# A change to a kernel

A Trainium2 kernel in raw Bass. Each change is traced through the code before it is run; then its result is given, and at the end why.

## The inputs

From the reference program:

~~~python
D_MODEL = 1024
BATCH = 1
SEQ = 256
DEPTH = 2
HEAD_DIM = 64
MIX_WIDTH = D_MODEL
N_HEADS_A = (MIX_WIDTH // 2) // (2 * HEAD_DIM)
DV_A = 2 * HEAD_DIM
N_HEADS_B = (MIX_WIDTH // 2) // HEAD_DIM
DILATED_PATTERNS = ((128, 1), (512, 4), (2048, 16))
N_HEADS_C = (MIX_WIDTH // 2) // HEAD_DIM
MOBA_BLOCK = 256
MOBA_TOPK = 3
MOBA_Q_CHUNK = 16
N_HEADS_D = (MIX_WIDTH // 2) // HEAD_DIM
FORGET_BIAS_INIT = 4.0
Q_BLOCK = 128
NUM_BUCKETS = 32
MAX_DISTANCE = 128
N_BIAS_HEADS = max(N_HEADS_A + N_HEADS_B, N_HEADS_C)
D_FF = -(-8 * D_MODEL // (3 * 256)) * 256
LN_EPS = 1e-5
DEEPNORM_ALPHA = (2 * DEPTH) ** 0.25
DEEPNORM_BETA = (8 * DEPTH) ** -0.25
ATTN_SCALE = HEAD_DIM ** -0.5
AB_SIZES = [N_HEADS_A * 2 * HEAD_DIM, N_HEADS_A * 2 * HEAD_DIM, N_HEADS_A * DV_A,
            N_HEADS_B * HEAD_DIM, N_HEADS_B * HEAD_DIM, N_HEADS_B * HEAD_DIM]
CD_SIZES = [N_HEADS_C * HEAD_DIM] * 3 + [N_HEADS_D * HEAD_DIM] * 3 + [N_HEADS_D]
IN_AB = sum(AB_SIZES)
def setup_inputs(seed=0):
    out = dict(first_inputs(seed))
    for name, value in second_inputs(seed + 1).items():
        if name != "x":
            out[name + "_2"] = value
    return out
def setup_inputs(seed=0):
    import zlib
    import numpy as np
    out = dict(_drawn_inputs(seed))
    spreads = {}
    factors = {'b_ada': 2.987,
     'diff_subln_g': 8.0,
     'forget_b': 24.696,
     'ssd_conv_b_2': 3.359,
     's5_a_re_2': 64.0,
     's5_b_re_2': 2.892,
     's5_b_im_2': 2.887,
     's5_c_re_2': 2.883,
     's5_c_im_2': 2.886,
     's5_b_glu_2': 8.0,
     'attn_q_norm_2': 8.0,
     'attn_k_norm_2': 8.0,
     'attn_rel_bias_2': 8.0,
     'pool_scale_2': 3.12}
    for name, (base, spread) in spreads.items():
        noise = np.random.default_rng([zlib.crc32(name.encode()), seed]).standard_normal(out[name].shape)
        drawn = base * np.exp(spread * noise) if base else spread * noise
        out[name] = jnp.asarray(drawn.astype(out[name].dtype))
    for name, factor in factors.items():
        out[name] = (out[name] * factor).astype(out[name].dtype)
    return out
~~~

## The kernel

This version passes the check below. Parts that the changes do not touch are left out, as marked.

~~~python
from contextlib import ExitStack
import numpy as np
import concourse.bass as bass
from concourse import mybir
F32 = mybir.dt.float32
F32R = mybir.dt.float32r
BF16 = mybir.dt.bfloat16
ACT = mybir.ActivationFunctionType
ALU = mybir.AluOpType
AX = mybir.AxisListType
P = 128
T = 256
TT = T // P
D = 1024
KC = D // P
# ... lines 16 to 38 left out
TR = {n: i for i, n in enumerate(["ab", "o_ab", "ff0", "cd", "o_cd", "ff1", "f1a", "even", "o_even", "f2a", "f1b",
# ... lines 40 to 42 left out
LO0 = USED0 = EVAC0 = 3
C_FF1, C_MIX, C_FF2, C_CONVB, C_CONVW, C_SSDN, C_GLUB, C_PSCALE, C_S5D, C_SUBLN, C_QN, C_KN = (
    0, 16, 32, 48, 56, 88, 92, 96, 100, 104, 105, 106)
NCOL = 107
# ... lines 47 to 61 left out
    add = np.stack([causal] * 4 + [dilated] * 8 + [causal] * 8).astype(np.float32)
# ... lines 63 to 68 left out
def build_program(nc, a, out):
    ctx = ExitStack()
    with ctx:
# ... lines 72 to 75 left out
        bank = [ctx.enter_context(nc.psum_tensor(f"bank{i}", [P, 512], F32)) for i in range(8)]
# ... lines 77 to 80 left out
        t32 = sb("t32", [P, KC, T])
        hH = sb("hH", [P, KC, T], F32R)
        hL = sb("hL", [P, KC, T], F32R)
        mix = sb("mix", [P, 10368])
# ... lines 85 to 87 left out
        ident = sb("ident", [P, P])
        ones = sb("ones", [P, P])
        zeros = sb("zeros", [P, 640], BF16)
        cols = sb("cols", [P, NCOL])
        colC = sb("colC", [P, 48])
        adaC = sb("adaC", [P, 2, 32])
        lower = sb("lower", [P, P])
        upper = sb("upper", [P, P])
        silc = sb("silc", [P, KC])
# ... lines 97 to 103 left out
        rowR = sb("rowR", [P, T])
# ... lines 105 to 113 left out
        qT = carve(mix, 0, KC, T)
        kT = carve(mix, 2048, KC, T)
        v = carve(mix, 4096, TT, D)
        bias = carve(mix, 6144, 12, T)
        sW = carve(mix, 9216, 2, 384)
        sil = carve(mix, 0, TT, UC)
        act = carve(mix, 512, TT, UC)
        tF = carve(mix, 1024, KC, T)
        ada_raw = carve(late, 0, 2, KC * 512)
# ... lines 123 to 129 stand in the diff
              "odd": (carve(late, 4096, 512), carve(late, 4608, 256))}
        late_acc = [carve(mix, at, 512) for at in (3072, 3584, 8192, 8704)]
        ada_b = carve(late, 9216, 2, 512)
        first_b = gate1[:].rearrange("p a (b c) -> p (a b) c", c=512)
        raw_full = [sem(f"raw_full{i}") for i in range(RING)]
        ada_full = [sem(f"ada_full{i}") for i in range(2)]
        hi_ready, lo_ready, unit_used = sem("hi_ready"), sem("lo_ready"), sem("unit_used")
        proj_evac = sem("proj_evac")
        ada_step = [sem(f"ada_step{i}") for i in range(2)]
        ada_mm = [sem(f"ada_mm{i}") for i in range(2)]
        ada_out = [sem(f"ada_out{i}") for i in range(2)]
        nat_ready, tr_done, t32_ready, t32_odd, th_ready, tl_ready = (
            sem(s) for s in ("nat_ready", "tr_done", "t32_ready", "t32_odd", "th_ready", "tl_ready"))
# ... lines 143 to 151 left out
        setup_in, toep_out, toep_in, out_done = (sem(s) for s in ("setup_in", "toep_out", "toep_in", "out_done"))
        events = {}
        def ev(name):
            if name not in events:
                events[name] = sem("e_" + name)
            return events[name]
# ... lines 158 to 183 left out
        def toep_tile(row, heads):
            return bass.AP(toep, row * TOEP, [[1, P], [TOEP, heads], [1, T]])
# ... lines 186 to 192 left out
        PAIR0 = {"ab": 0, "cd": 8, "odd": 16}
        def copies(name, p):
            return {"ab": p if p <= 4 else 2 * p - 4, "cd": 12 + 2 * p, "odd": 28 + 2 * p}[name]
        def shared_values(name, p):
            return name == "ab" and p < 4
# ... lines 198 to 204 stand in the diff
        SUM_BANK = {n: (4, 5, 6, 7) if n in ("o_ab", "o_cd") else (0, 1, 4, 5) if n == "o_even" else (0, 1, 2, 3) for n in SUMS}
        O_BANK = (4, 5, 0, 1)
        BUSY = {"ff0": (5, 9), "cd": (2, 5), "ff1": (5, 9), "f1a": (2, 9), "even": (0, 6)}
        BUSY_BANK = {n: 4 if n in ("ff0", "ff1") else 0 for n in TR}
# ... lines 209 to 218 left out
        ones_col = ones[:, 0:1]
# ... lines 220 to 226 left out
        lam = carve(small, 64, 8)
# ... lines 228 to 231 left out
        neg_lam = small[:, 138:139]
# ... lines 233 to 240 left out
        SET = 6144
        rows = mix[0:NCOL, SET:SET + P]
# ... lines 243 to 486 left out
        def even_act(act_e, A, step, split_py, row_copy, upper_part):
# ... lines 488 to 490 left out
            def first_tap(k):
                act_e.wait_ge(proj_evac, u0 + k + 1 + EVAC0)
                for c in (2 * k, 2 * k + 1):
                    last = A(xbcT[:, c, :], xpad[:, c, 0:T], ACT.Identity, scale=cols[:, C_CONVW + c:C_CONVW + c + 1],
                             bias=cols[:, C_CONVB + c:C_CONVB + c + 1])
# ... lines 496 to 592 left out
        def even_dve(dve, step, split_py, lower_part):
            TTn, TS, STT = dve.tensor_tensor, dve.tensor_scalar, dve.scalar_tensor_tensor
# ... lines 595 to 843 left out
        def odd_act(act_e, A, step, split_py, row_copy, pair_probs, pair_copy, pair_out, pair_direct):
# ... lines 845 to 878 left out
            for g, c in enumerate((2, 3, 6, 7)):
                last = A(t32[:, c, :], bank[6 + g // 2][:, (g % 2) * T:(g % 2) * T + T], ACT.Copy,
                         scale=cols[:, C_PSCALE + g:C_PSCALE + g + 1])
# ... lines 882 to 905 left out
        def odd_dve(dve, step, split_py, pair_maxima, pair_normalise, lower_parked, lower_direct):
            TTn, TS = dve.tensor_tensor, dve.tensor_scalar
# ... lines 908 to 992 left out
        def _(sp):
            def unit(slot, n, src):
                sp.wait_ge(lo_ready, n + (LO0 - RING + 1))
                dst, half = raw[:, slot, :].rearrange("p (k c) -> p k c", k=src.shape[1]), src.shape[1] // 2
                for k in (0, half):
                    sp.dma_start(dst[:, k:k + half, :], src[:, k:k + half, :]).then_inc(raw_full[slot], 16)
# ... lines 999 to 1006 left out
            def straight(name, units, first=0):
                for u, src in enumerate(units[first:], first):
                    n = START[name] + u
                    unit(n % RING, n, src)
            def ffn(name):
                wg, g0, wu, u0, wd = ffn_w[name]
                n0 = START[name]
                def gate_up(slot, n, half, c0):
                    sp.wait_ge(lo_ready, n + (LO0 - RING + 1))
                    dst = raw[:, slot, :].rearrange("p (k c) -> p k c", c=2 * UC)
                    for at, w, first in ((0, wg, g0), (UC, wu, u0)):
                        src = w[D // 2 * half:D // 2 * half + D // 2, bass.ds(c0 + first, UC)].rearrange("(k p) c -> p k c", p=P)
                        sp.dma_start(dst[:, :, at:at + UC], src).then_inc(raw_full[slot], 16)
                gate_up(n0 % RING, n0, 0, 0)
                gate_up((n0 + 1) % RING, n0 + 1, 1, 0)
                with sp.Fori(1, FC - 1) as i:
                    n = i * 3 + (n0 - 1)
                    gate_up((n0 + 2) % RING, n, 0, i * UC)
                    gate_up((n0 + 3) % RING, n + 1, 1, i * UC)
                    unit((n0 + 4) % RING, n + 2, row_unit(wd, i * UC - UC))
                gate_up((n0 + 29) % RING, n0 + 29, 0, FF - UC)
# ... lines 1028 to 1053 stand in the diff
            straight("o_cd", [row_unit(o_w["o_cd"], UC * u) for u in range(4)])
            ffn("ff1")
            ffn("f1a")
            straight("even", [col_unit(a["even_w_in_2"][0], c) for c in EVEN_COLS])
            straight("o_even", [row_unit(o_w["o_even"], UC * u) for u in range(4)])
            ffn("f2a")
            ffn("f1b")
            straight("odd", [col_unit(a["odd_w_in_2"][0], c) for c in ODD_COLS])
            straight("o_odd", [row_unit(o_w["o_odd"], UC * u) for u in (2, 3, 0, 1)])
            ffn("f2b")
            for n, (tt, h) in enumerate(((0, 0), (0, 1), (1, 0), (1, 1))):
                c = slice(512 * h, 512 * h + 512)
                sp.wait_ge(ev("x_final"), n + 1)
                sp.dma_start(out[0][P * tt:P * tt + P, c], x[:, tt, c]).then_inc(out_done, 16)
            sp.wait_ge(out_done, 64)
        @block.gpsimd
        def _(pool):
# ... lines 1071 to 1073 left out
            def ada(l, slot, c0, used):
                pool.wait_ge(ada_step[slot], used)
                pool.dma_start(ada_b[0:1, slot, :], a["b_ada"][l:l + 1, bass.ds(c0, 512)]).then_inc(ada_full[slot], 16)
                pool.dma_start(ada_raw[:, slot, :].rearrange("p (k c) -> p k c", k=KC),
                               a["w_ada"][l][:, bass.ds(c0, 512)].rearrange("(k p) c -> p k c", p=P))\
                    .then_inc(ada_full[slot], 16)
            def late_halves(l, c0, used):
                rows = ada_raw[:, 1, :].rearrange("p (k c) -> p k c", k=KC)
                src = a["w_ada"][l][:, bass.ds(c0, 512)].rearrange("(k p) c -> p k c", p=P)
                pool.wait_ge(ada_step[1], used + 44)
                pool.dma_start(ada_b[0:1, 1, :], a["b_ada"][l:l + 1, bass.ds(c0, 512)]).then_inc(ada_full[1], 16)
                pool.dma_start(rows[:, 0:KC // 2, :], src[:, 0:KC // 2, :]).then_inc(ada_full[1], 16)
                pool.wait_ge(ada_step[1], used + 48)
                pool.dma_start(rows[:, KC // 2:KC, :], src[:, KC // 2:KC, :]).then_inc(ev("late_half"), 16)
# ... lines 1088 to 1098 left out
            pool.wait_ge(ev("toep_rows"), 2)
            pool.dma_start(toep.ap()[0:20, :], toepA).then_inc(toep_out, 16)
# ... lines 1101 to 1110 stand in the diff
            ada(0, 1, 3584, 24)
            ada(0, 0, 2560, 24)
            ada(0, 1, 4096, 32)
# ... lines 1114 to 1118 left out
            def load_ln(l, n):
                pool.dma_start(lnv[:, 0, :], a["ln_g"][l, n:n + 1, :].to_broadcast([P, D])).then_inc(ln_loaded, 16)
                pool.dma_start(lnv[:, 1, :], a["ln_b"][l, n:n + 1, :].to_broadcast([P, D])).then_inc(ln_loaded, 16)
            for l in range(2):
                pool.wait_ge(nat_ready, 2 * TR[("o_ab", "o_cd")[l]] + 2)
# ... lines 1124 to 1126 left out
                if l == 0:
                    pool.dma_start(bias[:, 0:8, :], toep_tile(12, 8)).then_inc(toep_in, 16)
# ... lines 1129 to 1238 left out
        def _(act_e):
# ... lines 1240 to 1247 left out
            def split_py(n):
                split(n % RING, n, n // RING + 1)
            def ada_evac(slot, cnt, gdst=None, cdst=None, b=None):
                act_e.wait_ge(ada_mm[slot], cnt + 2)
                if gdst is not None:
                    A(gdst, bank[b or 7][:], ACT.Copy, bias=1.0).then_inc(ada_out[slot], 1)
                else:
                    A(cdst, bank[b or (0, 3)[slot]][:, 0:4], ACT.Copy).then_inc(ada_out[slot], 1)
            def upper_part(name, g):
                if name in T32_ODD and g % 2:
                    act_e.wait_ge(t32_odd, T32_ODD[name] + g // 2 + 1)
                else:
                    act_e.wait_ge(t32_ready, T32[name] + (g // 2 if name in T32_ODD else g) + 1)
                A(hH[:, 2 * g:2 * g + 2, :], t32[:, 2 * g:2 * g + 2, :], ACT.Copy).then_inc(th_ready, 1)
# ... lines 1262 to 1290 left out
            def transposed(name, scale=None, offset=0.0, groups=4, direct=False):
                for g in range(groups):
                    if not direct:
                        if g % 2 == 0:
                            act_e.wait_ge(tr_done, TRD[name] + g + 2)
                            for c in (2 * g + 2, 2 * g + 3):
                                last = A(t32[:, c, :], bank[TURN_BANK[name][1 + g]][:, (c % 2) * T:(c % 2) * T + T], ACT.Identity,
                                         scale=scale(c), bias=offset(c) if offset else 0.0)
                            last.then_inc(t32_odd, 1)
                        upper_part(name, g)
                        continue
                    act_e.wait_ge(tr_done, TRD[name] + g + 1)
                    order = backwards if name == "o_odd" else blocks
                    for c in (2 * g, 2 * g + 1):
                        last = A(blocks(hH[:, c, :]), order(bank[TURN_BANK[name][g]][:, (c % 2) * T:(c % 2) * T + T]), ACT.Copy,
                                 scale=scale(c) if scale else 1.0)
                    last.then_inc(th_ready, 1)
            def mixer(name, o, l):
# ... lines 1309 to 1319 left out
                def upper_turned(g):
                    act_e.wait_ge(tr_done, TRD[o] + g + 1)
                    for c in (2 * g, 2 * g + 1):
                        last = A(blocks(hH[:, c, :] if g else aH[:, c, :]), backwards(bank[O_BANK[g]][:, (c % 2) * T:(c % 2) * T + T]), ACT.Copy,
                                 scale=cols[:, C_SUBLN:C_SUBLN + 1])
# ... lines 1325 to 1501 left out
            def normed_piece(name, e, tt, half):
                g = 2 * tt + half
                act_e.wait_ge(tr_done, TRD[name] + g + 1)
                for k in range(4):
                    c = 4 * half + k
                    last = A(tF[:, c, tt * P:tt * P + P], bank[TURN_BANK[name][g]][:, k * P:k * P + P], ACT.Identity,
                             scale=lnS[:, e, c:c + 1], bias=lnS[:, e, 8 + c:9 + c])
# ... lines 1509 to 1529 left out
            def rms_pieces(name, early):
                for tt in range(TT):
                    square(name, tt)
                    for half in range(2):
                        act_e.wait_ge(t32_ready, T32[name] + 2 * tt + half + 1)
                        upper_piece(tt, half)
                    split_py(early if tt == 0 else START[name] + 2)
            def square(name, tt):
                if name == "f1a":
                    act_e.wait_ge(ev("x_done"), 7 + tt)
                else:
                    act_e.wait_ge(nat_ready, 2 * TR[name] + tt + 1)
                step(A(junk, x[:, tt, :], ACT.Square, scale=1.0 / 32.0, accum_out=xss[:, tt:tt + 1]))
                A(std[:, tt:tt + 1], xss[:, tt:tt + 1], ACT.Sqrt, bias=eps_rms).then_inc(ssq_ready, 1)
            def rms_turned(name, scale, direct):
                square(name, 0)
                split_py(START[name] + 1)
                transposed(name, scale, direct=direct)
                square(name, 1)
                split_py(START[name] + 2)
            def row_copy(name):
                act_e.wait_ge(row_mm, ROW[name] + 1)
                A(rowR[:], bank[7][:, T:2 * T], ACT.Copy).then_inc(row_ready, 1)
# ... lines 1553 to 1563 stand in the diff
                            (C_GLUB, a["s5_b_glu_2"]), (C_PSCALE, a["pool_scale_2"]), (C_SUBLN, a["diff_subln_g"])):
                n = int(np.prod(src.shape)) // P
                load(rows[at:at + n, :], src.rearrange("a (k p) -> (a k) p", p=P))
            load(rows[C_S5D:C_S5D + 4, :], a["s5_d_2"][0].rearrange("(m g) i -> m (g i)", m=4))
            for at, src in ((C_QN, a["attn_q_norm_2"]), (C_KN, a["attn_k_norm_2"])):
                load(rows[at:at + 1, 0:HD], src)
                load(rows[at:at + 1, HD:P], src)
            load(rowC[0:16, :], a["s5_a_re_2"][0].rearrange("(n g) p -> n (g p)", g=2))
            load(rowC[16:32, :], a["s5_a_im_2"][0].rearrange("(n g) p -> n (g p)", g=2))
# ... lines 1573 to 1590 stand in the diff
            for l, (p, o, f) in enumerate((("ab", "o_ab", "ff0"), ("cd", "o_cd", "ff1"))):
                joined = lambda at, e: (lambda c: lnS[:, e, at + c:at + c + 1])
# ... lines 1593 to 1598 left out
                if l == 0:
                    root(1, 0)
                    root(1, 1)
                    act_e.wait_ge(ada_mm[1], 15)
                    A(adaC[:, 1, 16:32], bank[1][:, 0:16], ACT.Copy).then_inc(ada_out[1], 1)
# ... lines 1604 to 1625 left out
        def _(dve):
            step = Chain(dve, v_step)
            TTn, TS, STT = dve.tensor_tensor, dve.tensor_scalar, dve.scalar_tensor_tensor
            def split(slot, n):
# ... lines 1630 to 1632 left out
                TTn(wL[:, slot, :], raw[:, slot, :], wH[:, slot, :].bitcast(F32), ALU.subtract).then_inc(lo_ready, 1)
            def split_py(n):
                split(n % RING, n)
            def split_quarters(n):
                dve.wait_ge(hi_ready, n + 1)
# ... lines 1638 to 1659 stand in the diff
                    dve.wait_ge(ada_mm[slot], cnt + 1)
                acc = ada_acc[:, slot, :]
                for k in range(lo, hi):
                    if (slot, cnt, k) == (1, 5, 4):
                        dve.wait_ge(ev("late_half"), 16)
                    if k:
                        dve.wait_ge(ada_step[slot], cnt * 8 + k)
                    STT(acc, ada_raw[:, slot, 512 * k:512 * k + 512], silc[:, k:k + 1], ada_b[:, slot, :] if k == 0 else acc,
                        ALU.mult, ALU.add).then_inc(ada_step[slot], 1)
            def late_half(b, half, held=None):
                if half:
                    dve.wait_ge(ev("late_half"), b * 16 + 32)
                else:
                    dve.wait_ge(ada_full[1], b * 32 + 160)
                    if held is None:
                        dve.wait_ge(ada_mm[1], b + 7)
                acc = ada_acc[:, 1, :] if held is None else held
                for k in range(4 * half, 4 * half + 4):
                    if k:
                        dve.wait_ge(ada_step[1], b * 8 + (48 + k))
                    STT(acc, ada_raw[:, 1, 512 * k:512 * k + 512], silc[:, k:k + 1], ada_b[:, 1, :] if k == 0 else acc,
                        ALU.mult, ALU.add).then_inc(ada_step[1], 1)
            def lower_part(r, g):
                dve.wait_ge(th_ready, 4 * r + g + 1)
                TTn(hL[:, 2 * g:2 * g + 2, :], t32[:, 2 * g:2 * g + 2, :], hH[:, 2 * g:2 * g + 2, :].bitcast(F32),
                    ALU.subtract).then_inc(tl_ready, 1)
            def transposed(name, scale=None, offset=None, whole=True, groups=4, direct=False):
                r, base = TR[name], TRD[name]
                if direct:
                    for g in range(groups):
                        dve.wait_ge(th_ready, 4 * r + g + 1)
                        for c in (2 * g, 2 * g + 1):
                            src, upper_c = bank[TURN_BANK[name][g]][:, (c % 2) * T:(c % 2) * T + T], hH[:, c, :].bitcast(F32)
                            if scale:
                                last = STT(hL[:, c, :], src, scale(c), upper_c, ALU.mult, ALU.subtract)
                            else:
                                last = TTn(blocks(hL[:, c, :]), backwards(src), blocks(upper_c), ALU.subtract)
                        last.then_inc(tl_ready, 1)
                    return
                if whole:
                    dve.wait_ge(tr_done, base + groups)
                for g in range(groups):
                    if g % 2 and groups == 4:
                        lower_part(r, g - 1)
                        continue
                    dve.wait_ge(tr_done, base + g + 1)
                    for c in (2 * g, 2 * g + 1):
                        src, dst = bank[TURN_BANK[name][g]][:, (c % 2) * T:(c % 2) * T + T], t32[:, c, :]
                        sc = scale(c) if scale else None
                        if offset:
                            last = TS(dst, src, sc, offset(c), ALU.mult, ALU.add)
                        elif sc is not None:
                            last = TS(dst, src, sc, None, ALU.mult)
                        else:
                            last = dve.tensor_copy(dst, src)
                    last.then_inc(t32_ready, 1)
                    if g:
                        lower_part(r, g - 1)
                lower_part(r, groups - 1)
            def pair_maxima(name, p, banks):
# ... lines 1720 to 1723 left out
                for m, (_, _, _, _, b, _) in enumerate(HEADS[name][2 * p:2 * p + 2]):
# ... lines 1725 to 1728 left out
                    for tt, (lo, hi, bb) in enumerate(((0, 128, b0), (128, 384, b1))):
                        last = dve.tensor_tensor_reduce(out=sW[:, m, lo:hi], in0=bank[banks[m]][:, lo:hi], in1=bb,
                                                        scale=-1.0, scalar=3.0e38, op0=ALU.add, op1=ALU.min,
# ... lines 1732 to 1751 left out
            def mixer(name, o, l):
# ... lines 1753 to 1763 left out
                def forget(s):
                    if s == 1:
# ... lines 1766 to 1769 left out
                        STT(F8[0], F8[1], -1.0, F8[1], ALU.mult, ALU.min).then_inc(ev("fd_abs"), 1)
# ... lines 1771 to 1777 left out
                    elif s == 4:
                        s5_angle()
                    elif s == 5:
                        dve.wait_ge(ev("forget_hi"), 1)
                        TTn(F8L[:, 0:128], F8[3][:, 0:128], F8H[:, 0:128].bitcast(F32), ALU.subtract)
                        TTn(F8L[:, 128:384], F8[3], F8H[:, 128:384].bitcast(F32), ALU.subtract).then_inc(ev("forget_lo"), 1)
                split_py(n0 + 3)
# ... lines 1785 to 1790 stand in the diff
                            split_py(n0 + 4)
                    else:
                        pair_normalise(name, p)
                    if l == 0 and s == 10:
                        sq = qT[:, 0:4, :].rearrange("p (a k) t -> p a (k t)", a=TT)
# ... lines 1796 to 1978 left out
            def rms_piece(name, tt, half, gain):
# ... lines 1980 to 1982 left out
                TTn(tF[:, c, t], bank[TURN_BANK[name][g]][:].rearrange("p (k t) -> p k t", k=4), by, ALU.mult).then_inc(t32_ready, 1)
            def rms_pieces(y, name, gain):
                residual_half(y, 0, 0)
                residual_half(y, 0, 1).then_inc(nat_ready, 1)
# ... lines 1987 to 1990 left out
                residual_half(y, 1, 1).then_inc(nat_ready, 1)
# ... lines 1992 to 2000 left out
            def row_scale(name, tt):
                dve.wait_ge(ssq_ready, 2 * RMS[name] + tt + 1)
                last = dve.reciprocal(rstd[:, tt:tt + 1], std[:, tt:tt + 1])
                if name in ROW:
                    step(last)
                    last = TS(diag[:, tt, :], ident[:], rstd[:, tt:tt + 1], None, ALU.mult)
                last.then_inc(diag_ready, 1)
            def rms_turned(name, scale, direct):
                transposed(name, scale, direct=direct, whole=False)
                split_py(START[name] + 1)
# ... lines 2011 to 2029 stand in the diff
            step(dve.memset(toepE[:, 383:384], 0.0))
            dve.tensor_copy(toepE[:, 128:383], relrow[:, 255:0:-1]).then_inc(ev("toep_rows"), 1)
            dve.tensor_tensor_reduce(out=lamrow[:, 0:64], in0=lamrow[:, 0:64], in1=lamrow[:, 64:128], scale=1.0,
# ... lines 2033 to 2045 stand in the diff
            dve.wait_ge(ev("cols_tr"), 1)
            dve.tensor_copy(lnC[:], bank[2][:, 176:240])
            dve.tensor_copy(colC[:], bank[2][:, 128:176]).then_inc(ev("cols_ready"), 1)
# ... lines 2049 to 2064 stand in the diff
            def s5_angle():
                dve.wait_ge(ev("s5_dt"), 1)
                step(TTn(th, dt, ai, ALU.mult))
                step(TS(t10, th, 1.0 / (2.0 * np.pi), ROUND_MAGIC, ALU.mult, ALU.add))
                step(TS(t10, t10, ROUND_MAGIC, None, ALU.subtract))
                step(STT(r, t10, -TWO_PI_PARTS[0], th, ALU.mult, ALU.add))
                step(STT(r, t10, -TWO_PI_PARTS[1], r, ALU.mult, ALU.add))
                step(STT(r, t10, -TWO_PI_PARTS[2], r, ALU.mult, ALU.add))
                step(TS(r, r, 3.1415925, -3.1415925, ALU.min, ALU.max))
                step(TTn(th, dt, ar, ALU.mult))
                dve.sem_inc(ev("s5_angle"), 1)
# ... lines 2076 to 2154 left out
        def _(pe):
# ... lines 2156 to 2185 left out
            def part(slot, n, dst, tokens, lo, hi, name=None):
                if lo == 0:
                    pe.wait_ge(lo_ready, n + (LO0 + 1))
                H, L = (w[:, slot, :].rearrange("p (k c) -> p k c", k=KC) for w in (wH, wL))
                for half, k in (by_pairs() if name else by_halves())[lo:hi]:
                    at, out_c = slice(half * P, half * P + P), slice(half * T, half * T + T)
                    if name and half == 0 and k % 2 == 0:
                        pe.wait_ge(tl_ready, 4 * TR[name] + k // 2 + 1)
                    if tokens:
                        pairs = ((hH[:, k, at], H[:, k, :]), (hH[:, k, at], L[:, k, :]), (hL[:, k, at], H[:, k, :]))
                    else:
                        pairs = ((H[:, k, at], hH[:, k, :]), (H[:, k, at], hL[:, k, :]), (L[:, k, at], hH[:, k, :]))
                    for i, (w, z) in enumerate(pairs):
                        last = mm(dst[:, out_c], w, z, start=opens(name, half, k, i), stop=(k == KC - 1 and i == 2), skip_group_check=True)
                if hi == 2 * KC:
                    last.then_inc(unit_used, 1)
# ... lines 2202 to 2228 left out
            def ada(l, slot, cnt, gate, b=None):
                pe.wait_ge(ada_step[slot], cnt * 8 + 8)
                pe.wait_ge(ada_out[slot], cnt + 1)
                acc = ada_acc[:, slot, :]
                if gate:
                    mm(bank[b or 7][:], ones[:], acc, start=True, stop=True).then_inc(ada_mm[slot], 1)
                else:
                    b = bank[b or (0 if slot == 0 else 3)]
                    for u in range(4):
                        last = mm(b[:, u:u + 1], acc[:, u * P:u * P + P], ones_col, start=True, stop=True)
                    last.then_inc(ada_mm[slot], 1)
            def keep_busy(b, count):
                for _ in range(count):
                    mm(bank[b][:], zeros[:, 0:128], zeros[:, 128:640], start=True, stop=True, skip_group_check=True)
# ... lines 2243 to 2257 left out
            def transposed(name):
                busy = BUSY[name] if name in BUSY else (0, 0)
                if name in ("ab", "cd"):
                    keep_busy(TURN_BANK[name][0], busy[0])
                    turn_tile(name, 0)
                if name == "cd":
                    held_columns()
                turn_tile(name, 1)
                keep_busy(BUSY_BANK[name], busy[1])
                if name == "cd":
                    pe.wait_ge(ada_out[1], 12)
# ... lines 2269 to 2332 left out
            def mixer(name, o, l):
                n0, u0, G0 = START[name], PROJ[name], PAIR0[name]
                def dense(lo, hi):
                    for u in range(12):
                        first, end = max(lo - 16 * u, 0), min(hi - 16 * u, 16)
                        if first >= end:
                            continue
                        if first == 0:
                            pe.wait_ge(proj_evac, u0 + u + EVAC0 - 2)
                        part((n0 + u) % RING, n0 + u, bank[4 + u % 3], u % 3 == 2, first, end, None if u else name)
# ... lines 2343 to 2356 left out
                def turn_o(g):
# ... lines 2358 to 2362 left out
                    last.then_inc(tr_done, 1)
                def out_half(u, tt, sides=(0, 1)):
                    n = n0 + 12 + u
                    if tt == 0:
                        pe.wait_ge(tl_ready, 4 * TR[o] + u + 1)
                        pe.wait_ge(lo_ready, n + (LO0 + 1))
                    high, low = (aH, aL) if l == 0 and u == 0 else (hH, hL)
                    if (l, u, tt) == (0, 0, 0):
                        rows_half(n % RING, high, low, 0, 0, True, False, o, (0,))
                        pe.wait_ge(tl_ready, 4 * TR[o] + 2)
                        sides = (1,)
                    last = rows_half(n % RING, high, low, 2 * u, tt, u == 0, u == 3, o, sides)
                    if tt == 1 and sides[-1] == 1:
# ... lines 2376 to 2387 stand in the diff
                        if p >= 1:
                            turn(p - 1)
                        scores(p)
                    elif p >= 1:
# ... lines 2392 to 2399 left out
                    if l == 0 and s in (6, 8, 11):
                        pe.wait_ge(ada_out[0 if s == 8 else 1], 5 if s == 11 else 4)
# ... lines 2402 to 2405 left out
                if l == 0:
                    pe.wait_ge(ada_out[0], 5)
                evacuated(11)
                out_half(0, 1)
                if l == 0:
                    ada_turn(*ADA_TURN[l][13], 2)
                    pe.wait_ge(ada_out[1], 6)
# ... lines 2413 to 2426 left out
            def ffn(name, after=None, with_ada=False):
# ... lines 2428 to 2557 left out
                rows_half(a_slot, aH, aL, 0, 1, False, False, None, (1,)).then_inc(unit_used, 1)
# ... lines 2559 to 2563 left out
                rows_half(b_slot, hH, hL, 0, 1, False, True, None, (1,)).then_inc(unit_used, 1)
# ... lines 2565 to 2572 left out
            def drive_weights(r):
# ... lines 2574 to 2578 left out
                for i in range(4):
                    f = 4 * r + i
                    last = pe.transpose(bank[7][:, i * P:i * P + P], SD[:, f // 16, f % 16, :], ident[:])
                last.then_inc(ev("sd_tr"), 1)
            def ada_late(b):
                pe.wait_ge(ada_step[1], b * 8 + 56)
                pe.wait_ge(ada_out[1], b + 7)
# ... lines 2586 to 2613 stand in the diff
                mixer(p, o, l)
                ffn(f, with_ada=(l == 0))
            for l, (f1, p, o, f2) in enumerate((("f1a", "even", "o_even", "f2a"), ("f1b", "odd", "o_odd", "f2b"))):
                ffn(f1, p)
                transposed(p)
                if l == 0:
                    even_pe(pe, mm, cols_unit, part, rows_half, rows_last, narrow, row_bc, keep_busy, turn_tile)
# ... lines 2621 to 2638 left out
~~~

## The check

Each version is built for the chip and then run in the instruction-level simulator with its race detector on. The run must end, and the outputs must be finite and agree with the reference within bounds. A version can fail by a data race, a semaphore race, a deadlock, NaN or inf, wrong values, a read of memory that it has not written, or a refusal by the build. The simulator fills memory that was never written with NaN and refuses most reads of bytes that still belong to an earlier tile. The race detector takes semaphore waits and drains, with what follows from them, as order. Queue order serves between TensorE's matmuls and transposes, except in the row-tile case below; on another engine it does not order a compute instruction's write after an earlier compute instruction's read, whatever the distance. It also counts as data races, when nothing orders them, two engines on one PSUM bank and 32-partition quadrant, reads included; two matmuls from different row tiles of one tiling mode into one bank and quadrant; and two Pool instructions in which different Q7 cores both read or both write the same 16 partitions, the cores being counted from each operand's start partition. A wait on an engine's compute instruction covers its earlier compute instructions. Most reads of SBUF or PSUM bytes last written under another tensor's name are refused, padding included.

## Change 1, to the kernel above

~~~diff
--- before.py
+++ after.py
@@ -123,7 +123,9 @@
         ada_acc = carve(late, 8192, 2, 512)
         first_raw = [[z.rearrange("p (k c) -> p k c", c=512) for z in halves] for halves in
                      ((ada_raw[:, 0, 0:2048], ada_raw[:, 0, 2048:4096]), (ada_raw[:, 1, 0:2048], ada_raw[:, 1, 2048:4096]),
-                      (mix[:, 0:2048], mix[:, 2048:4096]), (t32[:].rearrange("p k t -> p (k t)"), mix[:, 4096:6144]))]
+                      (mix[:, 0:2048], mix[:, 2048:4096]), (ada_raw[:, 0, 0:2048], ada_raw[:, 0, 2048:4096]))]
+        FIRST = (2, 0, 3, 1)
+        silz = rowR[:].rearrange("p (k m) -> p k m", m=32)
         lnv = carve(mix, 4096, 2, D)
         gate1 = sb("gate1", [P, 2, D])
         pW = {"ab": (gate1[:, 1, 0:512], gate1[:, 1, 512:768]), "cd": (carve(late, 4096, 512), carve(late, 4608, 256)),
@@ -198,7 +200,7 @@
         LEAD, STEPS = 36, 13
         PARKED = {"ab": {4: 2}, "cd": {p: p for p in range(5)}, "odd": {0: 0}}
         TURN_BANK = {n: (0, 1, 2, 3) if n in ("ff0", "ff1") else (2, 3, 6, 7) if n == "f2a" else (4, 6, 5, 7) if n in FFN
-                     else (4, 5, 6, 7) for n in TR}
+                     else (4, 5, 1, 7) if n == "ab" else (4, 5, 6, 7) for n in TR}
         GU_BANK, ACT_BANK = (4, 5), 6
         def gu_bank(name, i, tt):
             return 7 if name == "f1a" and isinstance(i, int) and (i, tt) == (1, 0) else GU_BANK[tt]
@@ -1028,26 +1030,23 @@
                 gate_up((n0 + 30) % RING, n0 + 30, 1, FF - UC)
                 unit((n0 + 31) % RING, n0 + 31, row_unit(wd, FF - 2 * UC))
                 unit((n0 + 32) % RING, n0 + 32, row_unit(wd, FF - UC))
-            def first_ada(b):
+            def first_piece(i):
                 for half in range(2):
-                    k, at = (2 if (b, half) == (0, 0) else 0), KC // 2 * half
-                    src = a["w_ada"][0][P * (at + k):P * at + D // 2, 512 * b:512 * b + 512]
-                    sp.dma_start(first_raw[b][half][:, k:KC // 2, :], src.rearrange("(k p) c -> p k c", p=P))\
-                        .then_inc(ev(f"ada_in{b}{half}"), 16)
-            def first_quarter():
-                src = a["w_ada"][0][0:2 * P, 0:512]
-                sp.dma_start(first_raw[0][0][:, 0:2, :], src.rearrange("(k p) c -> p k c", p=P)).then_inc(ev("ada_quarter"), 16)
+                    rows, c0 = D // 2 * half, 512 * FIRST[i]
+                    src = a["w_ada"][0][rows:rows + D // 2, c0:c0 + 512]
+                    sp.dma_start(first_raw[i][half], src.rearrange("(k p) c -> p k c", p=P)).then_inc(ev(f"ada_in{i % 3}{half}"), 16)
             sp.dma_start(rows_c, a["c"].rearrange("o (k p) -> (o k) p", p=P)).then_inc(ev("first_in"), 16)
             sp.dma_start(ident[:], a["k_ident"]).then_inc(ev("first_in"), 16)
-            first_quarter()
-            first_ada(0)
-            first_ada(1)
-            first_ada(2)
-            first_ada(3)
+            first_piece(0)
+            sp.dma_start(x[:], a["x"][0].rearrange("(a p) d -> p a d", p=P)).then_inc(ev("x_in"), 16)
             ab_units = [col_unit(a["w_in_ab"][0], 1536 * (u // 6) + 256 * (u // 3 % 2) + 512 * (u % 3)) for u in range(12)]
             straight("ab", ab_units[0:1])
-            sp.dma_start(x[:], a["x"][0].rearrange("(a p) d -> p a d", p=P)).then_inc(ev("x_in"), 16)
-            straight("ab", ab_units, 1)
+            first_piece(1)
+            straight("ab", ab_units[0:2], 1)
+            first_piece(2)
+            sp.wait_ge(ev("first_sum"), 1)
+            first_piece(3)
+            straight("ab", ab_units, 2)
             straight("o_ab", [row_unit(o_w["o_ab"], UC * u) for u in range(4)])
             ffn("ff0")
             qkv("cd", a["w_in_cd"][0])
@@ -1101,10 +1100,10 @@
             pool.dma_start(toep.ap()[20:28, :], toepE).then_inc(toep_out, 16)
             pool.wait_ge(toep_out, 32)
             pool.wait_ge(ev("cols_tr"), 1)
-            pool.wait_ge(ev("x_in"), 16)
-            pool.dma_start(bias[:, 0:12, :], toep_tile(0, 12)).then_inc(toep_in, 16)
-            pool.wait_ge(ada_step[1], 16)
             pool.wait_ge(raw_full[2], 32)
+            pool.dma_start(bias[:, 0:4, :], toep_tile(0, 4)).then_inc(toep_in, 16)
+            pool.dma_start(bias[:, 4:12, :], toep_tile(4, 8)).then_inc(ev("toep_more"), 16)
+            pool.wait_ge(ev("first_sum"), 4)
             ada(0, 1, 3072, 16)
             pool.wait_ge(unit_used, USED0 + 3)
             ada(0, 0, 2048, 16)
@@ -1553,11 +1552,13 @@
             def load(dst, src):
                 act_e.dma_start(dst, src).then_inc(ev("rows_in"), 16)
             act_e.wait_ge(ev("first_b_zero"), 1)
-            act_e.dma_start(first_b[0:1, 0, :], a["b_ada"][0:1, 0:512]).then_inc(ev("first_b0"), 16)
+            act_e.dma_start(first_b[0:1, 0, :], a["b_ada"][0:1, 0:512]).then_inc(ev("first_b"), 16)
             act_e.wait_ge(ev("first_b_zero"), 2)
             act_e.dma_start(first_b[0:1, 1:4, :].rearrange("p a c -> p (a c)"), a["b_ada"][0:1, 512:2048]).then_inc(ev("first_b"), 16)
             step(A(small[:, 139:140], eps_ln, ACT.Silu))
             act_e.wait_ge(ev("c_cols"), 1)
+            act_e.wait_ge(ev("consts"), 1)
+            A(silz[:, :, 0], bank[0][:, 0:8], ACT.Silu).then_inc(ev("silc"), 1)
             A(silc[:], bank[0][:, 0:8], ACT.Silu).then_inc(ev("silc"), 1)
             for at, src in ((C_FF1, a["ffn1_norm_2"]), (C_MIX, a["mix_norm_2"]), (C_FF2, a["ffn2_norm_2"]),
                             (C_CONVB, a["ssd_conv_b_2"]), (C_CONVW, a["ssd_conv_w_2"][0]), (C_SSDN, a["ssd_norm_2"]),
@@ -1573,18 +1574,30 @@
             load(rowL[0:32, :], a["ln_g"].rearrange("l n (k p) -> (l n k) p", p=P))
             load(rowL[32:64, :], a["ln_b"].rearrange("l n (k p) -> (l n k) p", p=P))
             load(dt2, a["s5_log_dt_2"][0].rearrange("(n g) -> n g", g=2))
-            def first_ada(b):
-                ada_evac(b % 2, b // 2, cdst=adaC[:, 0, 4 * b:4 * b + 4])
-            first_ada(0)
+            def first_out(i):
+                b = FIRST[i]
+                act_e.wait_ge(ev("first_cols"), i + 1)
+                A(adaC[:, 0, 4 * b:4 * b + 4], bank[0][:, 16 + 4 * i:20 + 4 * i], ACT.Copy, bias=1.0 if b >= 2 else 0.0)\
+                    .then_inc(ev("first_out"), 1)
+            def first_turned(h):
+                act_e.wait_ge(ev("first_out"), 2 * h + 2)
+                act_e.wait_ge(tr_done, 2 * h + 2)
+                for c in (4 * h + 2, 4 * h + 3):
+                    last = A(t32[:, c, :], bank[TURN_BANK["ab"][2 * h + 1]][:, (c % 2) * T:(c % 2) * T + T], ACT.Identity,
+                             scale=adaC[:, 0, 8 + c:9 + c], bias=adaC[:, 0, c:c + 1])
+                last.then_inc(t32_odd, 1)
+                upper_part("ab", 2 * h)
+                upper_part("ab", 2 * h + 1)
+            first_out(0)
+            split_py(0)
+            first_out(1)
+            first_turned(0)
+            split_py(1)
             act_e.wait_ge(ev("lam_part"), 1)
             A(lam[0:1, 2:4], lam[0:1, 0:2], ACT.Exp).then_inc(ev("lam_part"), 1)
-            first_ada(1)
-            first_ada(2)
-            split_py(0)
-            first_ada(3)
-            act_e.wait_ge(ev("scale_ready"), 1)
-            transposed("ab", lambda c: adaC[:, 0, 8 + c:9 + c], lambda c: adaC[:, 0, c:c + 1])
-            split_py(1)
+            first_out(2)
+            first_out(3)
+            first_turned(1)
             split_py(2)
             act_e.wait_ge(ev("cols_ready"), 2)
             e = 0
@@ -1638,22 +1651,15 @@
                 for half, done in enumerate((ev("lo_half"), lo_ready)):
                     at = slice(UNIT // 2 * half, UNIT // 2 * half + UNIT // 2)
                     TTn(wL[:, n % RING, at], raw[:, n % RING, at], wH[:, n % RING, at].bitcast(F32), ALU.subtract).then_inc(done, 1)
-            def ada(slot, cnt, first=None):
-                if first is None:
-                    dve.wait_ge(ada_full[slot], cnt * 32 - 32)
+            def ada(slot, cnt):
+                dve.wait_ge(ada_full[slot], cnt * 32 - 32)
                 dve.wait_ge(ada_mm[slot], cnt + 1)
                 acc = ada_acc[:, slot, :]
-                rows_b = ada_b[:, slot, :] if first is None else first_b[:, first, :]
                 for k in range(KC):
-                    if (first, k) == (0, 0):
-                        dve.wait_ge(ev("ada_quarter"), 16)
-                    elif first is not None and (first, k) in ((0, 2), (0, 4), (1, 0), (1, 4), (2, 0), (2, 4), (3, 0), (3, 4)):
-                        dve.wait_ge(ev(f"ada_in{first}{2 * k // KC}"), 16)
-                    src = ada_raw[:, slot, 512 * k:512 * k + 512] if first is None else first_raw[first][2 * k // KC][:, k % (KC // 2), :]
                     if k:
                         dve.wait_ge(ada_step[slot], cnt * 8 + k)
-                    STT(acc, src, silc[:, k:k + 1], rows_b if k == 0 else acc, ALU.mult, ALU.add)\
-                        .then_inc(ada_step[slot], 1)
+                    STT(acc, ada_raw[:, slot, 512 * k:512 * k + 512], silc[:, k:k + 1], ada_b[:, slot, :] if k == 0 else acc,
+                        ALU.mult, ALU.add).then_inc(ada_step[slot], 1)
             def ada_some(slot, cnt, lo, hi):
                 if lo == 0:
                     dve.wait_ge(ada_full[slot], cnt * 32 - 32)
@@ -1785,6 +1791,8 @@
                 dve.wait_ge(toep_in, (16, 32)[l])
                 for s in range(STEPS):
                     p = s // 2
+                    if (l, s) == (0, 8):
+                        dve.wait_ge(ev("toep_more"), 16)
                     if s % 2 == 0:
                         pair_maxima(name, p, (0, 1))
                         if s == 0:
@@ -2011,19 +2019,33 @@
                 row_scale(name, 0)
                 row_scale(name, 1)
                 split_py(START[name] + 2)
-            for s, k in ((lo_ready, LO0), (unit_used, USED0), (proj_evac, EVAC0), (nat_ready, 2), (ada_mm[0], 1),
-                         (ada_mm[1], 1), (ada_out[0], 1), (ada_out[1], 1)):
+            for s, k in ((lo_ready, LO0), (unit_used, USED0), (proj_evac, EVAC0), (nat_ready, 2), (ada_mm[0], 3),
+                         (ada_mm[1], 3), (ada_out[0], 3), (ada_out[1], 3), (ada_step[0], 16), (ada_step[1], 16)):
                 dve.sem_inc(s, k)
+            dve.memset(rowR[:], 0.0).then_inc(ev("consts"), 1)
+            dve.memset(zeros[:], 0.0).then_inc(ev("consts"), 1)
             dve.memset(first_b[:, 0, :], 0.0)
             dve.memset(eps_ln, LN_EPS).then_inc(ev("first_b_zero"), 1)
             dve.memset(first_b[:, 1:4, :], 0.0).then_inc(ev("first_b_zero"), 1)
             dve.memset(ones[:], 1.0)
             dve.memset(eps_rms, RMS_EPS)
-            dve.memset(zeros[:], 0.0).then_inc(ev("consts"), 1)
-            dve.memset(ada_b[:], 0.0)
-            dve.wait_ge(ev("silc"), 1)
-            dve.wait_ge(ev("first_b0"), 16)
-            ada(0, 0, 0)
+            dve.memset(ada_b[:], 0.0).then_inc(ev("consts"), 1)
+            def first_acc(i):
+                dve.wait_ge(ev("first_sum"), i + 1)
+                if i >= 2:
+                    dve.wait_ge(ev("first_cols"), i - 1)
+                TTn(ada_acc[:, i % 2, :], bank[3][:], first_b[:, FIRST[i], :], ALU.add).then_inc(ev("first_acc"), 1)
+            def first_turned(h):
+                dve.wait_ge(ev("first_out"), 2 * h + 2)
+                dve.wait_ge(tr_done, 2 * h + 1)
+                for c in (4 * h, 4 * h + 1):
+                    last = TS(t32[:, c, :], bank[TURN_BANK["ab"][2 * h]][:, (c % 2) * T:(c % 2) * T + T], adaC[:, 0, 8 + c:9 + c],
+                              adaC[:, 0, c:c + 1], ALU.mult, ALU.add)
+                last.then_inc(t32_ready, 1)
+                lower_part(TR["ab"], 2 * h)
+                lower_part(TR["ab"], 2 * h + 1)
+            dve.wait_ge(ev("first_b"), 32)
+            first_acc(0)
             dve.wait_ge(ev("toep_mm"), 1)
             TTn(toepA, bank[1][0:20, 0:TOEP], addc, ALU.add).then_inc(ev("toep_rows"), 1)
             dve.tensor_copy(toepE[:, 0:128], relrow[:, 256:257].to_broadcast([8, 128]))
@@ -2033,13 +2055,14 @@
                                      scalar=0.0, op0=ALU.mult, op1=ALU.add, accum_out=lam[0:1, 0:1])
             dve.tensor_tensor_reduce(out=lamrow[:, 128:192], in0=lamrow[:, 128:192], in1=lamrow[:, 192:256], scale=1.0,
                                      scalar=0.0, op0=ALU.mult, op1=ALU.add, accum_out=lam[0:1, 1:2]).then_inc(ev("lam_part"), 1)
-            dve.wait_ge(ev("first_b"), 16)
-            ada(1, 0, 1)
+            split_py(0)
+            first_acc(1)
+            first_turned(0)
             dve.wait_ge(setup_in, 16 * SETUP_LOADS)
             dve.wait_ge(ev("rows_in"), 16 * ROW_LOADS)
             dve.tensor_copy(rowC[32:48, :].rearrange("n (g p) -> n g p", g=2), dt2.unsqueeze(2).to_broadcast([16, 2, HD]))\
                 .then_inc(ev("dt_rows"), 1)
-            ada(0, 1, 2)
+            split_py(1)
             dve.wait_ge(ev("lam_part"), 2)
             step(TTn(lam[0:1, 4:5], lam[0:1, 3:4], lam[0:1, 2:3], ALU.subtract))
             TS(lam[0:1, 5:6], lam[0:1, 4:5], -LAMBDA_INIT, None, ALU.add).then_inc(ev("lam_part"), 1)
@@ -2049,16 +2072,11 @@
             step(dve.tensor_copy(cols[:], bank[2][:, 0:NCOL]))
             TS(cols[:, C_SUBLN:C_SUBLN + 1], cols[:, C_SUBLN:C_SUBLN + 1], 1.0 - LAMBDA_INIT, None, ALU.mult)
             TS(cols[:, C_QN:C_QN + 1], cols[:, C_QN:C_QN + 1], ATTN_SCALE, None, ALU.mult).then_inc(ev("cols_ready"), 1)
-            ada(1, 1, 3)
-            split_py(0)
-            dve.wait_ge(ada_out[0], 3)
-            dve.wait_ge(ada_out[1], 3)
-            step(TS(adaC[:, 0, 8:16], adaC[:, 0, 8:16], 1.0, None, ALU.add))
-            dve.sem_inc(ev("scale_ready"), 1)
-            transposed("ab", lambda c: adaC[:, 0, 8 + c:9 + c], lambda c: adaC[:, 0, c:c + 1], whole=False)
+            first_acc(2)
+            first_acc(3)
+            first_turned(1)
             dve.wait_ge(ev("lam_part"), 4)
-            dve.tensor_copy(neg_lam, bank[1][:, 384:385])
-            split_py(1)
+            dve.tensor_copy(neg_lam, bank[2][:, 400:401])
             split_py(2)
             ar, ai = colC[:, 0:16], colC[:, 16:32]
             co, si, fr, fi, mag, t5, dt, th, r, sh, t10, t11 = (s5c[:, n, :] for n in range(12))
@@ -2376,12 +2394,17 @@
                         last.then_inc(unit_used, 1)
                 def ada_turn(slot, cnt, b):
                     ada(l, slot, cnt, slot == 0, b)
-                dense(0, 16)
+                if l == 0:
+                    first_half(0, 8)
+                    first_half(1, 8)
+                    dense(32, LEAD)
+                else:
+                    dense(0, 16)
                 if l == 1:
                     pe.wait_ge(t32_ready, T32["cd"] + 2)
                     pe.wait_ge(t32_odd, T32_ODD["cd"] + 2)
                     narrow(0).then_inc(ev("fd_mm"), 1)
-                dense(16, LEAD)
+                    dense(16, LEAD)
                 for s in range(STEPS):
                     p = s // 2
                     if s % 2 == 0:
@@ -2586,28 +2609,67 @@
                 for u in range(4):
                     last = mm(bank[7][:, u:u + 1], ada_acc[:, 1, u * P:u * P + P], ones_col, start=True, stop=True)
                 last.then_inc(ada_mm[1], 1)
+            def first_half(u, lo):
+                part(u, u, bank[4 + u], False, lo, lo + 8, "ab")
+            def first_sums(i, busy):
+                for half in range(2):
+                    pe.wait_ge(ev(f"ada_in{i % 3}{half}"), 16 * (i // 3 + 1))
+                    if i and half == 0:
+                        pe.wait_ge(ev("first_acc"), i)
+                    for j in range(4):
+                        last = mm(bank[3][32 * j:32 * j + 32, :], silz[:, 4 * half + j, :], first_raw[i][half][:, j, :],
+                                  start=(half == 0), stop=(half == 1), skip_group_check=True)
+                    keep_busy(6, busy[half])
+                last.then_inc(ev("first_sum"), 1)
+            def first_cols(i):
+                pe.wait_ge(ev("first_acc"), i + 1)
+                if i:
+                    pe.wait_ge(ev("first_out"), i)
+                for u in range(4):
+                    last = mm(bank[0][:, 16 + 4 * i + u:17 + 4 * i + u], ada_acc[:, i % 2, u * P:u * P + P], ones_col,
+                              start=True, stop=True)
+                last.then_inc(ev("first_cols"), 1)
             pe.wait_ge(ev("first_in"), 32)
             pe.transpose(bank[0][:, 0:8], rows_c, ident[0:8, 0:8]).then_inc(ev("c_cols"), 1)
-            pe.wait_ge(ev("consts"), 1)
+            pe.wait_ge(ev("consts"), 2)
+            keep_busy(6, 4)
+            pe.wait_ge(ev("silc"), 1)
+            first_sums(0, (4, 0))
+            pe.wait_ge(ev("consts"), 3)
             pe.wait_ge(ev("table_in"), 16 * 6)
             mm(bank[1][0:20, 0:TOEP], table, onehot, start=True, stop=True).then_inc(ev("toep_mm"), 1)
-            ada(0, 0, 0, False)
-            ada(0, 1, 0, False)
+            pe.wait_ge(ev("silc"), 2)
+            first_cols(0)
+            pe.wait_ge(ev("toep_rows"), 1)
+            pe.wait_ge(ev("x_in"), 16)
+            for tt in range(TT):
+                for k in range(KC):
+                    at = (k % 2) * T + tt * P
+                    last = pe.transpose(bank[TURN_BANK["ab"][k // 2]][:, at:at + P], x[:, tt, k * P:k * P + P], ident[:])
+                    if tt and k % 2:
+                        last.then_inc(tr_done, 1)
+            keep_busy(6, 12)
+            first_sums(1, (8, 0))
+            keep_busy(6, 3)
+            first_cols(1)
+            keep_busy(6, 10)
+            first_half(0, 0)
+            first_half(1, 0)
             pe.wait_ge(ev("rows_in"), 16 * ROW_LOADS)
             pe.wait_ge(ev("dt_rows"), 1)
             pe.transpose(bank[2][:, 0:NCOL], rows, ident[0:NCOL, 0:NCOL])
             pe.transpose(bank[2][:, 176:240], rowL, ident[0:64, 0:64])
             pe.transpose(bank[2][:, 128:176], rowC, ident[0:48, 0:48]).then_inc(ev("cols_tr"), 1)
-            ada(0, 0, 1, False)
-            pe.wait_ge(ev("toep_rows"), 1)
-            keep_busy(1, 16)
-            ada(0, 1, 1, False)
-            pe.wait_ge(ev("x_in"), 16)
-            transposed("ab")
+            first_sums(2, (0, 0))
+            keep_busy(6, 3)
+            first_cols(2)
+            keep_busy(6, 6)
+            first_sums(3, (8, 0))
             pe.wait_ge(ev("lam_part"), 3)
-            mm(bank[1][:, 384:385], ones[0:1, :], lam[0:1, 5:6], start=True, stop=True).then_inc(ev("lam_part"), 1)
-            pe.wait_ge(ada_out[0], 3)
-            keep_busy(0, 4)
+            mm(bank[2][:, 400:401], ones[0:1, :], lam[0:1, 5:6], start=True, stop=True).then_inc(ev("lam_part"), 1)
+            keep_busy(6, 3)
+            first_cols(3)
+            keep_busy(6, 10)
             for l, (p, o, f) in enumerate((("ab", "o_ab", "ff0"), ("cd", "o_cd", "ff1"))):
                 if l == 1:
                     transposed(p)
~~~

### Trace

1. Hunks in order.
- Layout: `first_raw[3]` now aliases `first_raw[0]`; `FIRST = (2, 0, 3, 1)`; `silz` is `rowR` as [128, 8, 32].
- `TURN_BANK["ab"]` becomes (4, 5, 1, 7).
- SP: `first_piece(i)` signals `ada_in{i % 3}{half}`; piece 3 follows `first_sum` 1; `x` moves earlier.
- Pool: `bias` load split (`toep_in`, `toep_more`); the `x_in` wait goes; `first_sum` 4 replaces `ada_step[1]` 16.
- ACT: both `first_b` DMAs share a semaphore; a Silu into `silz`; `first_out`, `first_turned`.
- DVE `ada` loses `first`; `toep_more` wait at s = 8.
- DVE start: presets 3/3/16, `consts` thrice, `first_acc`, `first_turned`, `neg_lam` from bank 2.
- PE mixer: `first_half(0, 8)`, `first_half(1, 8)`, `dense(32, LEAD)`.
- PE start: `first_sums` (bank 3), `first_cols` (bank 0), `keep_busy(6, …)`, inline transposes.

2. Presets. The four removed `ada` calls gave each slot 16 `ada_step`, and `ada_mm` and `ada_out` 1 + 2 = 3. The new presets equal these. `first_b` is waited at its full 32, `ada_in0*` at 16 and then 32 with the second DMA behind `first_sum` 1. Counts agree.

3. `first_sums` values. `silz` column 0 holds silu(c) of chunk k, the other 31 columns are zero from `memset(rowR)`; ACT waits `consts` 1 first. Matmul j writes quadrant j of bank 3 with chunks j and j+4; each `start` clears only its own quadrant. Rows 0, 32, 64, 96 hold partial sums. `first_cols` sums partitions with `ones_col`, and `first_acc` adds `first_b` row 0 once. Piece FIRST[i] lands in `adaC[:, 0, 4b:4b+4]`, with +1 for b ≥ 2 (columns 8:16, the scale). `first_turned(0)` needs b = 2 and 0, given by `first_out` 2. All four matmuls share one row tile and use distinct column tiles, with the output at partition 32j. Values and operands hold.

4. Does `first_sum` fire after the right instruction? `last` is the final bank 3 matmul and `busy[1]` is 0 always. Bank 3 is rewritten behind `first_acc` i. `ada_acc[:, i % 2]` is rewritten behind `first_cols` i−1. Piece 3 overwrites `ada_raw` slot 0 behind `first_sum` 1; Pool's slot loads follow `first_sum` 4. Each has its wait.

5. Bank 0. PE `first_cols(0)` waits `silc` 2, so both Silu reads of `bank[0][:, 0:8]` are complete. `first_cols(i)` waits `first_out` i. The last read, `first_out(3)`, precedes ACT `upper_part`, whose `th_ready` feeds `tl_ready` 4, which `first_half(0, 8)` waits on; later scores into bank 0 come after.

6. Bank 1. The transposes wait `toep_rows` 1, the DVE read of the table product. DVE reads group 2 in `first_turned(1)`; ACT reads only groups 1 and 3 (banks 5, 7). `tr_done` gets four increments at tt = 1, k = 1, 3, 5, 7. No two engines meet here.

7. Banks 4 and 5 under `first_half(0, 0)` and `(1, 0)`. With `name` set, `by_pairs()[0:8]` is used; its body and `opens` are left out. The k = 0 step waits `tl_ready` 1, after DVE read bank 4; k = 2 waits `tl_ready` 2, after ACT read bank 5 (`t32_odd` 1, `upper_part`, `lower_part`). `first_half(1, 0)` starts after both. The accumulations stay open while other banks are used; nothing else writes banks 4 or 5. `keep_busy(6)` ends before `dense(32, 36)` writes bank 6, in PE order.

8. Deadlock walk. `first_half(0, 0)` needs `lo_ready` 4 (DVE `split_py(0)`, ACT `split_py(0)` after `first_out(0)`). `first_half(1, 0)` needs `lo_ready` 5: DVE `split_py(1)` follows `dt_rows`, needing only DMAs; ACT `split_py(1)` follows `first_turned(0)`. Then PE `cols_tr`, DVE copies, `first_acc(2)`. `first_sums(3)` needs `first_acc` 3, reachable. `lam_part` 2 comes from ACT before `first_out(2)`. SP unit 2 needs `lo_ready` at most 3 with RING ≥ 3, and follows piece 3. The chain runs through.

9. Bank 2, the moved `lam` matmul. Does PE's write to `bank[2][:, 400:401]` collide with DVE's copies `lnC`, `colC`, `cols` from bank 2? It follows `first_sums(3)`, which waits `first_acc` 3; `first_acc(2)` comes after those copies on DVE, and a wait covers earlier instructions. DVE reads it after `lam_part` 4. The later `ada_turn(…, 2)` writes are far behind `lo_ready` 6, from `split_py(2)` after the `neg_lam` copy. Ordered.

10. `mix` aliasing, piece 2 in `mix[:, 0:4096]`, which is `qT` and `kT`. The DMA write is first there. PE reads it in `first_sums(2)`; the evacuations into `qT`/`kT` follow `unit_used` of unit 0, raised by `first_half(0, 8)` later on PE. `bias` at 6144 overwrites `rows` behind `cols_tr`, unchanged. Safe.

11. `bias[:, 4:12]` on `toep_more`. DVE waits it at s = 8, p = 4. `shared_values` makes p < 4 differential pairs, and the `add` stack gives 4 causal rows first. `HEADS` is left out; the printed stack gives rows 0:4 to heads A, one per pair, and rows 4:12 to pairs 4 to 7. With `STEPS` 13 and `p = s // 2`, p runs 0 to 6, and s = 8 is p = 4. `toep_in` still totals 16, then 32. The removed `x_in` wait is covered, since `cols_tr` follows PE's `x_in` wait.

12. Removed `ones` ordering. `ones` is set before the `consts` 3 memset, which PE waits on before `first_cols(0)`. `zeros` is covered by `consts` 2. `eps_rms` is used far later. `ada_b` memset against Pool's DMA into `ada_b[0:1]`: Pool waits `first_sum` 4, which follows `consts` 3 on PE.

13. `gate1` holds `first_b`, and `pW["ab"]` is `gate1[:, 1, 0:768]`, `first_b` rows 2 and 3. Their reads are `first_acc(0)` and `(2)`, before `tl_ready` 4. Later writers follow the scores. `rowR` is rewritten by `row_copy` long after `first_sums(3)`, through chains of PE waits.

14. Same-engine pairs. DVE `first_turned`: `TS` writes `t32`, `lower_part` waits `th_ready`, which follows `t32_ready`. ACT writes `t32` groups 1 and 3 and `upper_part` waits `t32_odd` itself. ACT `first_turned` waits its own `first_out`. DVE `memset(first_b)` precedes the DMAs through `first_b_zero`; `first_b` 32 implies both. The two Silus write different tensors; `silc` is read by DVE `ada` after `ada_full`, behind `first_sum` 4 and so `silc` 2. Pool's first late `ada(0, 1, 3072, 16)` leads DVE to write `ada_acc[:, 1]`, read by `first_cols(3)`: the `ada_mm` preset no longer orders this, but that DVE work follows `first_turned(1)`, which waits `first_out` 4, itself after `first_cols` 4.

15. Semaphores. Removed: `ada_quarter`, `ada_in30`, `ada_in31`, `first_b0`, `scale_ready`. Added: `first_sum`, `first_acc`, `first_cols`, `first_out`, `toep_more`. The total is unchanged. Each new counter has a single producer engine; `consts` waits 1, 2, 3 are met in DVE order.

16. Weighing. No printed line leaves a conflict, a stall or a wrong count. The riskiest new access is the bank 2 write of step 9, closed by `pe.wait_ge(ev("first_acc"), i)` at i = 3; next is the interleaved use of banks 4 and 5, closed by the `tl_ready` waits. The version should pass.

Verdict before the run: it passes the check (chance of passing: 77 in 100).

### Result

The version passed the check. It also gave the right result on a Trainium2 chip.

## Why change 1 passed

A near version failed with a data race:

~~~text
PsumBankConflict: PSUM bank conflict (core 0): PE WRITE(bank0) and the earlier Activation READ(bank0) both use PSUM bank 0, partitions 0-31, and nothing orders them: the earlier instruction is Activation instruction #5 and engine PE is only synchronized with Activation instructions through #4.
Prior Instruction I-1236 : ACT Activation out=[dt.float32@s_silc_set:[[8, 128], [1, 8]]] in=[dt.float32@bank0_set:[[512, 128], [1, 8]], 0, 1, 0] func=ActivationFunctionType.Silu  update:S[e_silc]++1
[cut]
~~~

From that version to this one (the hunks that bear on the fault; 3 others are left out):

~~~diff
--- before.py
+++ after.py
@@ -2631,4 +2624,6 @@
             def first_cols(i):
                 pe.wait_ge(ev("first_acc"), i + 1)
+                if i:
+                    pe.wait_ge(ev("first_out"), i)
                 for u in range(4):
                     last = mm(bank[0][:, 16 + 4 * i + u:17 + 4 * i + u], ada_acc[:, i % 2, u * P:u * P + P], ones_col,
@@ -2644,4 +2639,5 @@
             pe.wait_ge(ev("table_in"), 16 * 6)
             mm(bank[1][0:20, 0:TOEP], table, onehot, start=True, stop=True).then_inc(ev("toep_mm"), 1)
+            pe.wait_ge(ev("silc"), 2)
             first_cols(0)
             pe.wait_ge(ev("toep_rows"), 1)
~~~

The change puts new traffic into PSUM bank 0. ACT now reads `bank[0][:, 0:8]` twice, into `silz` and then into `silc`, and each read raises `silc` by 1. PE's `first_cols` writes `bank[0][:, 16 + 4 * i + u:17 + 4 * i + u]`, columns 16 to 31. The columns are disjoint from 0:8, but the Trainium skill, "PSUM — Partial Sum Buffer", states that two engines on one bank and quadrant collide even at different addresses, and the check counts such a pair as a race.

The wait `pe.wait_ge(ev("silc"), 1)` covers only the `silz` Silu. The near version had nothing more, and its message names the second Silu: I-1236, writing `s_silc_set` from `bank0_set`, ACT instruction #5, while PE was synchronized only through #4. The PE write is cut from the message; in the printed PE order the first write to bank 0 after that wait is `first_cols(0)`. This version adds `pe.wait_ge(ev("silc"), 2)` directly before `first_cols(0)`, which orders that read first.

The same rule applies to `first_cols(i)` against ACT's `first_out(i - 1)` read of bank 0; `pe.wait_ge(ev("first_out"), i)` closes it. A version lacking only that wait is not run. Before the change one Silu read bank 0, and PE's bank 0 write waited on `ada_step`, raised by DVE after its `silc` 1 wait.

The trace in hindsight. Step 5 decided it, naming the `silc` 2 and `first_out` i waits; step 16 ranked bank 2 as riskiest instead and omitted bank 0. Step 7's "nothing else writes banks 4 or 5" holds for the span it concerns, while the accumulations are open; the inline transposes write both banks before it, as `TURN_BANK["ab"]` is (4, 5, 1, 7), and `dense` uses `bank[4 + u % 3]` after it. Steps 7, 8, 10, 11 and 13 rested on left-out lines (`by_pairs`, `opens`, `RING`, the evacuations, `HEADS`, later writers). The pass settles those doubts for the simulator, and the chip run gave the right result.

To carry over. When a change adds a second ACT or DVE read of a PSUM bank, or a matmul into other columns of a bank that another engine reads, check that PE's wait value counts the last such read and not only the first, since disjoint columns in one bank and quadrant still conflict.
